# A change to a kernel

A Trainium2 kernel in Tile for eight cores. Each change is traced through the code before it is run; then its result is given, and at the end why.

## The inputs

From the reference program:

~~~python
D_MODEL = 1024
BATCH = 1
SEQ = 1024
DEPTH = 1
GDN_HEADS = 8
GDN_HEAD_DIM = 128
GDN_WIDTH = GDN_HEADS * GDN_HEAD_DIM
CONV_K = 5
GLA_HEADS = 4
GLA_KEY_DIM = D_MODEL // 2
GLA_VAL_DIM = D_MODEL
GLA_HEAD_K = GLA_KEY_DIM // GLA_HEADS
GLA_HEAD_V = GLA_VAL_DIM // GLA_HEADS
GLA_GATE_RANK = 16
GLA_GATE_NORMALIZER = 16.0
CHUNK = 64
NORM_EPS = 1e-6
IN_SIZES = [
    3 * GDN_WIDTH,
    GDN_WIDTH,
    GDN_HEADS,
    GDN_HEADS,
    GDN_HEADS,
    GDN_HEADS,
    GLA_KEY_DIM,
    GLA_KEY_DIM,
    GLA_VAL_DIM,
    GLA_VAL_DIM,
    GLA_GATE_RANK,
    GLA_GATE_RANK,
    D_MODEL,
    D_MODEL,
]
N_IN = int(sum(IN_SIZES))
IN_SPLITS = [int(s) for s in np.cumsum(IN_SIZES)[:-1]]
kernel_name = "bidir_gdn_gla_gated_hybrid"
_drawn_inputs = setup_float32
def setup_float32(seed: int = 0) -> dict:
    key = jax.random.key(0)
    ks = jax.random.split(key, 20)
    L, D = DEPTH, D_MODEL
    def nrm(k, shape, scale):
        return jax.random.normal(k, shape, jnp.float32) * scale
    def dt_bias(k):
        u = jax.random.uniform(k, (L, GDN_HEADS), jnp.float32)
        dt = jnp.exp(u * (math.log(0.1) - math.log(0.001)) + math.log(0.001))
        return dt + jnp.log(-jnp.expm1(-dt))
    def a_log(k):
        return jnp.log(jax.random.uniform(k, (L, GDN_HEADS), jnp.float32, 1.0, 16.0))
    return {
        "x": nrm(ks[0], (BATCH, SEQ, D), 1.0),
        "ln_pre_w": 1.0 + nrm(ks[1], (L, D), 0.02),
        "w_in": nrm(ks[2], (L, D, N_IN), D ** -0.5),
        "conv_w": nrm(ks[3], (L, CONV_K, 3 * GDN_WIDTH), CONV_K ** -0.5),
        "a_log_fwd": a_log(ks[4]),
        "a_log_bwd": a_log(ks[5]),
        "dt_bias_fwd": dt_bias(ks[6]),
        "dt_bias_bwd": dt_bias(ks[7]),
        "gdn_norm_w": 1.0 + nrm(ks[8], (L, GDN_HEAD_DIM), 0.02),
        "w_proj_gdn": nrm(ks[9], (L, GDN_WIDTH, D), GDN_WIDTH ** -0.5),
        "gk_w2_fwd": nrm(ks[10], (L, GLA_GATE_RANK, GLA_KEY_DIM), GLA_GATE_RANK ** -0.5),
        "gk_b2_fwd": nrm(ks[11], (L, GLA_KEY_DIM), 0.01),
        "gk_w2_bwd": nrm(ks[12], (L, GLA_GATE_RANK, GLA_KEY_DIM), GLA_GATE_RANK ** -0.5),
        "gk_b2_bwd": nrm(ks[13], (L, GLA_KEY_DIM), 0.01),
        "gla_norm_w": 1.0 + nrm(ks[14], (L, GLA_HEAD_V), 0.02),
        "w_proj_gla": nrm(ks[15], (L, GLA_VAL_DIM, D), GLA_VAL_DIM ** -0.5),
        "w_out": nrm(ks[16], (L, D, D), D ** -0.5),
        "ln_post_w": 1.0 + nrm(ks[17], (L, D), 0.02),
    }
def setup_float32(seed=0):
    import zlib
    import numpy as np
    out = dict(_drawn_inputs(seed))
    spreads = {}
    factors = {'gdn_norm_w': 21.851,
     'gk_b2_fwd': 25.664,
     'gk_b2_bwd': 26.59,
     'gla_norm_w': 23.866,
     'ln_post_w': 12.016}
    for name, (base, spread) in spreads.items():
        noise = np.random.default_rng([zlib.crc32(name.encode()), seed]).standard_normal(out[name].shape)
        drawn = base * np.exp(spread * noise) if base else spread * noise
        out[name] = __import__('jax').numpy.asarray(drawn.astype(out[name].dtype))
    for name, factor in factors.items():
        out[name] = (out[name] * factor).astype(out[name].dtype)
    return out
def setup_inputs():
    return {k: jnp.asarray(v).astype(jnp.bfloat16) for k, v in setup_float32(0).items()}
~~~

## The kernel

This version passes the check below.

~~~python
import numpy as np
import ml_dtypes
import concourse.bass as bass
import concourse.tile as tile
from concourse import mybir
from concourse.kernels.custom_comms.mesh import (
    tile_mesh_allgather_device,
    tile_mesh_alltoall_device,
)
BF = mybir.dt.bfloat16
F32 = mybir.dt.float32
ACT = mybir.ActivationFunctionType
ALU = mybir.AluOpType
EM40 = float(np.exp(-40.0))
GROUPS = [list(range(8))]
CORES = ("core_a", "core_b", "hbm")
HEADS = ("core_a", "core_b")
def input_shard_spec():
    return {
        "a_log_fwd": (None, CORES),
        "a_log_bwd": (None, CORES),
        "dt_bias_fwd": (None, CORES),
        "dt_bias_bwd": (None, CORES),
        "gk_w2_fwd": (None, None, HEADS),
        "gk_w2_bwd": (None, None, HEADS),
        "gk_b2_fwd": (None, HEADS),
        "gk_b2_bwd": (None, HEADS),
        "gla_norm_w": (None, "hbm"),
    }
def _constants():
    i = np.arange(128)
    le = (i[:, None] <= i[None, :]).astype(np.float32)
    ge = le.T
    gt = (i[:, None] > i[None, :]).astype(np.float32)
    lt = gt.T
    eye = np.eye(128, dtype=np.float32)
    one = np.ones((128, 128), np.float32)
    parts = {}
    cols = []
    at = 0
    def put(name, a):
        nonlocal at
        parts[name] = (at, a.shape[1])
        cols.append(a)
        at += a.shape[1]
    put("eye", eye)
    put("one", one)
    put("le", le)
    put("ge", ge)
    put("gt", gt)
    put("lt", lt)
    mid_f = (i < 64).astype(np.float32)[:, None]
    mid_b = (i >= 64).astype(np.float32)[:, None]
    z1 = np.zeros((128, 1))
    put("trif", np.concatenate([le - mid_f, mid_f, np.ones((128, 1)), 1 - mid_f, z1], 1) / 16)
    put("trib", np.concatenate([ge - mid_b, mid_b, np.ones((128, 1)), 1 - mid_b, z1], 1) / 16)
    put("mean", one / 128)
    put("epsq", one * 1.28e-4)
    c = np.arange(64)
    for k in range(7):
        s = 1 << k
        b, off = c // s, c % s
        put("cmf%d" % k, -((i // s)[:, None] == (2 * b + 1)[None, :]).astype(np.float32))
        put("cmb%d" % k, -((i // s)[:, None] == (2 * b)[None, :]).astype(np.float32))
    return np.concatenate(cols, 1).astype(ml_dtypes.bfloat16), parts
def kernel(tc, ins, outs):
    nc = tc.nc
    arr, parts = _constants()
    cdram = nc.inline_tensor(arr)
    spid = nc.sync.partition_id()
    vpid = nc.vector.partition_id()
    w_in = ins["w_in"]
    x = ins["x"]
    def sigmoid(dst, a, t):
        nc.scalar.activation(a, t, ACT.Exp, scale=-1.0)
        nc.scalar.activation(a, a, ACT.Ln, bias=1.0)
        nc.scalar.activation(dst, a, ACT.Exp, scale=-1.0)
    def after(later, earlier):
        tc.add_manual_dep(
            later.ins, earlier.ins.name,
            mybir.DependencyInfo(mybir.DependencyClass.NoSync, mybir.DependencyReason.DATA), reason="order",
        )
    with (
        tc.sbuf_pool(name="const", bufs=1) as cp,
        tc.sbuf_pool(name="big", bufs=4) as bp,
        tc.sbuf_pool(name="work", bufs=1) as wp,
        tc.sbuf_pool(name="tmp", bufs=2) as tp,
        tc.psum_pool(name="ps", bufs=2) as pp,
        tc.psum_pool(name="pl", bufs=3) as pl_,
        tc.psum_pool(name="pd", bufs=1) as pd_,
        tc.psum_pool(name="pg", bufs=2) as pg_,
    ):
        def ps(dt=F32, shape=None):
            return pp.tile(shape or [128, 512], dt, tag="ps", name="ps")
        def pd(dt=F32, shape=None):
            return pd_.tile(shape or [128, 512], dt, tag="pd", name="pd")
        def pg(dt=F32, shape=None):
            return pg_.tile(shape or [128, 512], dt, tag="pg", name="pg")
        def pl():
            return pl_.tile([128, 512], F32, tag="pl", name="pl")
        def W(name, shape, dt=BF, tag=None):
            return wp.tile(shape, dt, name=name, tag=tag or name)
        SLOT = {
            "diag": "s1", "KC": "s1", "AT": "s2", "gm": "s3", "aT": "s3", "DT": "s4", "ZT": "s4",
            "LT": "s5", "Sg": "s5", "qg": "s6", "kg": "s7", "at": "s8", "kgm": "s9", "gk": "s10", "Ssc": "s10",
            "qe": "s11", "hown": "a", "fin": "a", "ktok": "b", "mgT": "b", "sqk": "c", "oz": "c",
            "vT": "d", "rxa": "d", "qbT": "e", "rb": "e", "kbT": "f", "og": "f", "rT": "g",
        }
        def W4(name, shape):
            return wp.tile(shape, BF, name=name, tag=SLOT[name])
        def W2(name, shape):
            return wp.tile(shape, BF, name=name, tag=SLOT[name])
        def T2(name, shape=None, dt=F32):
            return tp.tile(shape or [128, 512], dt, name=name, tag="t2", bufs=3)
        def TF(name, shape=None, dt=F32):
            return tp.tile(shape or [128, 512], dt, name=name, tag="tf", bufs=3)
        def big(name):
            return bp.tile([128, 8, 1024], BF, name=name, tag="big")
        def f2(a):
            return a.rearrange("p a b -> p (a b)")
        def r4(a):
            return a.rearrange("p (a b) -> p a b", a=4)
        mm = nc.tensor.matmul
        NCST = arr.shape[1]
        cst = cp.tile([128, NCST], BF, name="cst")
        lrow = W("lrow", [8, 128])
        nc.gpsimd.dma_start(lrow[:], ins["ln_pre_w"][0].rearrange("(k p) -> k p", k=8))
        nc.gpsimd.dma_start(cst[:, 0:256], cdram[:, 0:256])
        wt = W("wt", [128, 8, 164])
        wab = W("wab", [128, 8, 32])
        nc.gpsimd.dma_start(wab[:], w_in[0, :, 4096:4128].rearrange("(k p) c -> p k c", p=128))
        nc.gpsimd.dma_start(wt[:, :, 128:160], w_in[0, :, 7200:7232].rearrange("(k p) c -> p k c", p=128))
        def C(name, lo=0, n=None):
            a, w = parts[name]
            return cst[:, a + lo : a + (w if n is None else lo + n)]
        def Cb(name, n):
            return C(name).unsqueeze(1).to_broadcast([128, n, parts[name][1]])
        eye = C("eye")
        nc.scalar.preload_act_table_set("natural_log_exp_and_others")
        x_sb = big("x_sb")
        xv = x[0].rearrange("(n p) d -> p n d", p=128)
        for lo, hi in ((0, 1), (1, 2), (2, 4), (4, 6)):
            nc.sync.dma_start(x_sb[:, lo:hi, :], xv[:, lo:hi, :])
        rows = W("rows", [32, 128])
        nc.vector.memset(rows[:], 0.0)
        wh = bp.tile([128, 8, 7, 128], BF, name="wh", tag="big")
        bases = [
            spid * 128, spid * 128 + 1024, spid * 128 + 2048, spid * 128 + 3072, spid * 128 + 6176,
            (spid // 2) * 128 + 4128, (spid // 2) * 128 + 4640,
        ]
        def load_wh(b):
            nc.sync.dma_start(
                wh[:, :, b, :], w_in[0, :, bass.ds(bases[b], 128)].rearrange("(k p) c -> p k c", p=128)
            )
        nc.sync.dma_start(
            wt[:, :, 0:128], w_in[0, :, bass.ds(spid * 128 + 5152, 128)].rearrange("(k p) c -> p k c", p=128)
        )
        nc.sync.dma_start(x_sb[:, 6:8, :], xv[:, 6:8, :])
        load_wh(1)
        for part in range(3):
            nc.sync.dma_start(
                rows[part * 5 : 5 + part * 5, :], ins["conv_w"][0, :, bass.ds(spid * 128 + part * 1024, 128)]
            )
        nc.sync.dma_start(cst[:, 256:], cdram[:, 256:])
        for b in (0, 2, 3, 4, 5, 6):
            load_wh(b)
        nc.gpsimd.dma_start(rows[15:16, :], ins["gdn_norm_w"][:, :])
        nc.gpsimd.dma_start(rows[16:17, :], ins["gla_norm_w"][:, :])
        srow = W("srow", [1, 4])
        for j, nm in enumerate(["dt_bias_fwd", "dt_bias_bwd", "a_log_fwd", "a_log_bwd"]):
            nc.gpsimd.dma_start(srow[:, j : j + 1], ins[nm][:, :])
        w2 = W("w2", [33, 256])
        nc.vector.memset(w2[:], 0.0)
        nc.gpsimd.dma_start(w2[0:16, 0:128], ins["gk_w2_fwd"][0])
        nc.gpsimd.dma_start(w2[16:32, 128:256], ins["gk_w2_bwd"][0])
        nc.gpsimd.dma_start(w2[32:33, 0:128], ins["gk_b2_fwd"][:, :])
        nc.gpsimd.dma_start(w2[32:33, 128:256], ins["gk_b2_bwd"][:, :])
        wpost = W("wpost", [128, 1024])
        nc.gpsimd.dma_start(wpost[:], ins["ln_post_w"][:, :].to_broadcast([128, 1024]))
        wz = T2("wz", [128, 512], BF)
        nc.vector.memset(wz[:], 0.0)
        t = pl()
        for _ in range(18):
            mm(t[:], wz[:, 0:128], wz[:], start=True, stop=True)
        ss = W("ss", [128, 8], F32)
        rs = W("rs", [128, 8], F32)
        hT = big("hT")
        lnw = W("lnw", [128, 8], F32)
        vtok = W("vtok", [128, 8, 128])
        rtok = W("rtok", [128, 8, 32])
        ab = W("ab", [128, 4, 8], F32)
        diag = W4("diag", [128, 15, 128])
        colT = W("colT", [128, 32], F32)
        u = wp.tile([128, 3, 1028], BF, name="u", tag="w6")
        nc.gpsimd.memset(u[:, :, 0:2], 0.0)
        nc.gpsimd.memset(u[:, :, 1026:1028], 0.0)
        for m in range(4):
            sl = slice(2 * m, 2 * m + 2)
            for n in range(2 * m, 2 * m + 2):
                junk = T2("junk", [128, 1024], BF)
                if n % 2 == 0:
                    nc.scalar.activation(junk[:], x_sb[:, n, :], ACT.Square, accum_out=ss[:, n : n + 1])
                else:
                    sqv = nc.vector.scalar_tensor_tensor(
                        junk[:], x_sb[:, n, :], 1.0, x_sb[:, n, :], op0=ALU.mult, op1=ALU.mult, accum_out=ss[:, n : n + 1]
                    )
            nc.scalar.activation(rs[:, sl], ss[:, sl], ACT.Ln, scale=1.0 / 1024, bias=1e-6)
            nc.scalar.activation(rs[:, sl], rs[:, sl], ACT.Exp, scale=-0.5)
            if m == 0:
                rp = ps(BF, [128, 1024])
                nc.tensor.transpose(rp[:, 0:8], lrow[:], eye[0:8, 0:8])
                lcp = nc.vector.tensor_copy(lnw[:], rp[:, 0:8])
                after(lcp, sqv)
            dg = tp.tile([128, 2, 128], BF, tag="dg", name="dg")
            for z in range(2):
                nc.vector.tensor_scalar(dg[:, z, :], eye, rs[:, 2 * m + z : 2 * m + z + 1], None, op0=ALU.mult)
            for k in range(0, 8, 2):
                tz = (pg, pd)[k // 2 % 2]()
                for kk in range(2):
                    for z in range(2):
                        mm(
                            tz[:, kk * 256 + z * 128 : kk * 256 + (z + 1) * 128],
                            x_sb[:, 2 * m + z, (k + kk) * 128 : (k + kk + 1) * 128], dg[:, z, :], start=True, stop=True,
                        )
                    dst = hT[:, k + kk, m * 256 : (m + 1) * 256]
                    src = tz[:, kk * 256 : (kk + 1) * 256]
                    if kk == 0:
                        hev = nc.vector.tensor_scalar(dst, src, lnw[:, k : k + 1], None, op0=ALU.mult)
                    else:
                        nc.scalar.activation(dst, src, ACT.Copy, scale=lnw[:, k + 1 : k + 2])
            if m == 0:
                wcp = nc.vector.tensor_copy(
                    wt[:, :, 160:164], wab[:].rearrange("p k (g h) -> p k g h", g=4)[:, :, :, bass.ds(vpid, 1)].squeeze(3)
                )
                after(wcp, hev)
            if m == 2:
                rp = ps(BF, [128, 1024])
                nc.tensor.transpose(rp[:, 0:32], rows[:], eye[0:32, 0:32])
                cev = nc.vector.tensor_copy(colT[:], rp[:, 0:32])
                after(cev, hev)
                for j in range(5, 10):
                    nc.vector.tensor_scalar(diag[:, j, :], eye, colT[:, j : j + 1], None, op0=ALU.mult)
            t = ps()
            for j in range(2):
                n = 2 * m + j
                for k in range(8):
                    mm(
                        t[:, j * 164 : j * 164 + 164], hT[:, k, n * 128 : (n + 1) * 128], wt[:, k, :],
                        start=(k == 0), stop=(k == 7),
                    )
            tv = t[:, 0:328].rearrange("p (n c) -> p n c", n=2)
            nc.vector.tensor_copy(ab[:, :, sl].rearrange("p g n -> p n g"), tv[:, :, 160:164])
            nc.vector.tensor_copy(rtok[:, sl, :], tv[:, :, 128:160])
            nc.scalar.activation(vtok[:, sl, :], tv[:, :, 0:128], ACT.Copy)
            t = pl()
            for k in range(8):
                mm(t[:, 0:256], wh[:, k, 1, :], hT[:, k, m * 256 : (m + 1) * 256], start=(k == 0), stop=(k == 7))
            nc.scalar.activation(u[:, 1, 2 + m * 256 : 258 + m * 256], t[:, 0:256], ACT.Copy)
        sp_ = ps()
        mm(sp_[:, 0:4], C("one")[0:1, :], srow[:], start=True, stop=True)
        sc = W("sc", [128, 4], F32)
        nc.vector.tensor_copy(sc[:], sp_[:, 0:4])
        nea = W("nea", [128, 2], F32)
        nc.scalar.activation(nea[:], sc[:, 2:4], ACT.Exp)
        nc.vector.tensor_scalar(nea[:], nea[:], -1.0, None, op0=ALU.mult)
        wga = big("wga")
        nc.sync.dma_start(wga[:], w_in[0, :, 7232:8256].rearrange("(k p) c -> p k c", p=128))
        hown = W2("hown", [128, 8, 128])
        nc.sync.dma_start(hown[:], hT[:, :, bass.ds(spid * 128, 128)])
        x_own = W("x_own", [128, 1024])
        nc.sync.dma_start(x_own[:], x[0, bass.ds(spid * 128, 128), :])
        wgb = big("wgb")
        nc.sync.dma_start(wgb[:], w_in[0, :, 8256:9280].rearrange("(k p) c -> p k c", p=128))
        def proj(b, half, pool):
            t = pool()
            for k in range(8):
                mm(t[:], wh[:, k, b, :], hT[:, k, half * 512 : (half + 1) * 512], start=(k == 0), stop=(k == 7))
            return t
        def uproj(b):
            for half in range(2):
                t = proj(b, half, ps)
                nc.scalar.activation(u[:, b, 2 + half * 512 : 2 + half * 512 + 512], t[:], ACT.Copy)
        gv = W("gv", [128, 4, 8], F32)
        for j in range(2):
            nc.vector.tensor_scalar(gv[:, j, :], ab[:, j, :], sc[:, j : j + 1], None, op0=ALU.add)
        nc.vector.tensor_scalar(gv[:, 2:4, :], ab[:, 2:4, :], -1.0, None, op0=ALU.mult)
        ga_ = W("ga_", [128, 4, 8], F32)
        nc.scalar.activation(ga_[:], gv[:], ACT.Abs)
        nc.scalar.activation(ga_[:], ga_[:], ACT.Exp, scale=-1.0)
        nc.scalar.activation(ga_[:], ga_[:], ACT.Ln, bias=1.0)
        nc.vector.scalar_tensor_tensor(ga_[:], gv[:], 0.0, ga_[:], op0=ALU.max, op1=ALU.add)
        gbf = W("gbf", [128, 2, 8])
        for j in range(2):
            nc.vector.tensor_scalar(gbf[:, j, :], ga_[:, j, :], nea[:, j : j + 1], None, op0=ALU.mult)
        beta = W("beta", [128, 2, 8], F32)
        nc.scalar.activation(beta[:], ga_[:, 2:4, :], ACT.Exp, scale=-1.0)
        kq = W("kq", [128, 8, 2, 128])
        vT = W2("vT", [128, 8, 128])
        def conv(b):
            for half in range(2):
                t = ps()
                for tap in range(5):
                    mm(
                        t[:], diag[:, b * 5 + tap, :], u[:, b, half * 512 + tap : half * 512 + tap + 512],
                        start=(tap == 0), stop=(tap == 4),
                    )
                hs = slice(4 * half, 4 * half + 4)
                th = T2("th")
                sigmoid(th[:], th[:], t[:])
                nc.vector.tensor_tensor(
                    kq[:, hs, 1 - b, :] if b < 2 else vT[:, hs, :], r4(th[:]), r4(t[:]), op=ALU.mult
                )
        conv(1)
        gf = W("gf", [128, 2, 8], F32)
        nc.vector.tensor_copy(gf[:], gbf[:])
        gm = W4("gm", [128, 2, 8, 128])
        nc.gpsimd.tensor_tensor(
            gm[:, 1, :, :], Cb("ge", 8), gf[:, 1, :].unsqueeze(2).to_broadcast([128, 8, 128]), op=ALU.mult
        )
        for n in range(8):
            nc.vector.tensor_scalar(gm[:, 0, n, :], C("le"), gf[:, 0, n : n + 1], None, op0=ALU.mult)
        t = ps()
        for d in range(2):
            for z, nm in enumerate((("le", "gt", "one"), ("ge", "lt", "one"))[d]):
                mm(t[:, (d * 3 + z) * 8 : (d * 3 + z) * 8 + 8], C(nm), gbf[:, d, :], start=True, stop=True)
        eG = W("eG", [128, 2, 3, 8], F32)
        nc.scalar.activation(eG[:].rearrange("p a b c -> p (a b c)"), t[:, 0:48], ACT.Exp)
        DT = W4("DT", [128, 2, 8, 128])
        grp = [(d, half) for half in range(2) for d in range(2)]
        for d, half in grp:
            hs = slice(4 * half, 4 * half + 4)
            t = ps()
            mm(t[:], C(("gt", "lt")[d]), f2(gm[:, d, hs, :]), start=True, stop=True)
            nc.scalar.activation(f2(DT[:, d, hs, :]), t[:], ACT.Exp)
        for j in (0, 1, 2, 3, 4, 10, 11, 12, 13, 14):
            nc.gpsimd.tensor_scalar(diag[:, j, :], eye, colT[:, j : j + 1], None, op0=ALU.mult)
        sqk = W2("sqk", [128, 8, 128])
        for half in range(2):
            hs = slice(4 * half, 4 * half + 4)
            nc.vector.tensor_tensor(sqk[:, hs, :], kq[:, hs, 0, :], kq[:, hs, 0, :], op=ALU.mult)
        t = ps()
        for n in range(8):
            mm(t[:, n : n + 1], sqk[:, n, :], C("one", 0, 1), start=True, stop=True)
        k2 = W("k2", [128, 8], F32)
        rk2 = W("rk2", [128, 8], F32)
        sk2 = W("sk2", [128, 8], F32)
        hp = W("hp", [128, 8], F32)
        nc.gpsimd.memset(hp[:], 0.5)
        nc.vector.tensor_scalar(k2[:], t[:, 0:8], 1e-6, None, op0=ALU.add)
        nc.vector.reciprocal(rk2[:], k2[:])
        nc.gpsimd.tensor_tensor(sk2[:], k2[:], hp[:], op=ALU.pow)
        c0 = W("c0", [128, 2, 8], F32)
        ck = W("ck", [128, 2, 8], F32)
        for d in range(2):
            nc.vector.tensor_tensor(c0[:, d, :], beta[:, d, :], rk2[:], op=ALU.mult)
            nc.vector.tensor_tensor(ck[:, d, :], c0[:, d, :], eG[:, d, 1, :], op=ALU.mult)
        for d, half in grp:
            for n in range(4 * half, 4 * half + 4):
                nc.vector.tensor_scalar(DT[:, d, n, :], DT[:, d, n, :], c0[:, d, n : n + 1], None, op0=ALU.mult)
        LT = W4("LT", [128, 2, 8, 128])
        for half in range(2):
            hs = slice(4 * half, 4 * half + 4)
            t = ps()
            for j in range(4):
                n = 4 * half + j
                mm(t[:, j * 128 : (j + 1) * 128], kq[:, n, 0, :], kq[:, n, 0, :], start=True, stop=True)
            for d in range(2):
                nc.vector.tensor_tensor(LT[:, d, hs, :], r4(t[:]), DT[:, d, hs, :], op=ALU.mult)
                nc.gpsimd.tensor_tensor(DT[:, d, hs, :], DT[:, d, hs, :], Cb(("le", "ge")[d], 4), op=ALU.mult)
        X = {}
        XT = {}
        for d, half in grp:
            X[d, half] = W("X%d%d" % (d, half), [128, 512])
            XT[d, half] = W("XT%d%d" % (d, half), [128, 512])
            nc.gpsimd.tensor_copy(r4(X[d, half][:]), Cb("eye", 4))
            nc.gpsimd.tensor_copy(r4(XT[d, half][:]), Cb("eye", 4))
        def zview(a, s):
            return a.rearrange("p (b z s) -> p z b s", z=2, s=s)
        def cview(a, s):
            return a.rearrange("p (b s) -> p b s", s=s)
        def level(k):
            s = 1 << k
            for half in range(2):
                tt = pl()
                T1s = []
                for d in range(2):
                    z = d
                    t = tt[:, d * 256 : d * 256 + 256]
                    Xa = X[d, half][:]
                    cm = C(("cmf%d", "cmb%d")[d] % k)
                    T1 = tp.tile([128, 512], BF, tag="T%d%d" % (d, half), name="T1")
                    nc.gpsimd.tensor_copy(r4(T1[:]), Cb("eye", 4))
                    T1s.append(T1)
                    T1z = zview(T1[:], s)[:, z]
                    for j in range(4):
                        mm(
                            cview(t[:, j * 64 : (j + 1) * 64], s), LT[:, d, 4 * half + j, :],
                            zview(Xa[:, j * 128 : (j + 1) * 128], s)[:, z], start=True, stop=True,
                        )
                    nc.vector.tensor_tensor(
                        T1z.rearrange("p (j b) s -> p j b s", j=4),
                        t.rearrange("p (j b s) -> p j b s", j=4, s=s),
                        cview(cm, s).unsqueeze(1).to_broadcast([128, 4, 64 // s, s]), op=ALU.mult,
                    )
                for d in range(2):
                    z, zo = d, 1 - d
                    Xa, XTa = X[d, half][:], XT[d, half][:]
                    T1 = T1s[d]
                    Xz = zview(Xa, s)[:, z]
                    T1z = zview(T1[:], s)[:, z]
                    tt = pl()
                    t, t2 = tt[:, 0:256], tt[:, 256:512]
                    if 0 < k < 6:
                        for j in range(4):
                            mm(
                                cview(t[:, j * 64 : (j + 1) * 64], s), XTa[:, j * 128 : (j + 1) * 128],
                                zview(T1[:, j * 128 : (j + 1) * 128], s)[:, z], start=True, stop=True,
                            )
                    XTz = zview(XTa, s)[:, zo]
                    for j in range(4):
                        mm(
                            cview(t2[:, j * 64 : (j + 1) * 64], s), T1[:, j * 128 : (j + 1) * 128],
                            zview(XTa[:, j * 128 : (j + 1) * 128], s)[:, zo], start=True, stop=True,
                        )
                    if k == 0:
                        nc.vector.tensor_tensor(Xz, T1z, Xz, op=ALU.add)
                    elif k < 6:
                        nc.vector.tensor_tensor(Xz, cview(t, s), Xz, op=ALU.add)
                    nc.scalar.activation(XTz, cview(t2, s), ACT.Copy)
        gz = W("gz", [128, 1024])
        zz = W("zz", [128, 1024])
        tga = W("tga", [128, 1024])
        tgb = W("tgb", [128, 1024])
        qbT = W2("qbT", [128, 8, 128])
        kbT = W2("kbT", [128, 8, 128])
        def qk_unit(b, half):
            hs = slice(4 * half, 4 * half + 4)
            t = proj(b, half, pd)
            dst, sc_ = ((qbT, 128.0**-0.5), (kbT, 1.0))[b - 5]
            nc.scalar.activation(f2(dst[:, hs, :]), t[:], ACT.Copy, scale=sc_)
        def silu_unit(b, half):
            dst, col = ((zz, 15), (gz, 16))[b - 3]
            t = proj(b, half, pd)
            th = TF("th")
            hs = slice(half * 512, half * 512 + 512)
            nc.vector.tensor_scalar(dst[:, hs], t[:], colT[:, col : col + 1], None, op0=ALU.mult)
            thb = tp.tile([128, 512], BF, tag="sqf", name="thb", bufs=1)
            sigmoid(thb[:], th[:], t[:])
            nc.vector.tensor_tensor(dst[:, hs], dst[:, hs], thb[:], op=ALU.mult)
        def gate_unit(wg, dst, half):
            t = pd()
            for j in range(4):
                c = half * 512 + j * 128
                for k in range(8):
                    mm(t[:, j * 128 : (j + 1) * 128], wg[:, k, c : c + 128], hown[:, k, :], start=(k == 0), stop=(k == 7))
            th = TF("th")
            sigmoid(dst[:, half * 512 : (half + 1) * 512], th[:], t[:])
        def gla_attn(d):
            tri = ("trif", "trib")[d]
            for half in range(2):
                t = pg()
                for j in range(4):
                    n = 4 * half + j
                    mm(
                        t[:, j * 128 : (j + 1) * 128], gk[:, n, d * 128 : (d + 1) * 128], C(tri, 0, 128),
                        start=True, stop=True,
                    )
                hs = slice(4 * half, 4 * half + 4)
                for dst, src, s in ((qg, qbT, 1.0), (kg, kbT, -1.0)):
                    e = tp.tile([128, 4, 128], BF, tag="eg", name="eg")
                    nc.scalar.activation(f2(e[:]), t[:], ACT.Exp, scale=s)
                    nc.vector.tensor_tensor(dst[:, d, hs, :], src[:, hs, :], e[:], op=ALU.mult)
            msk = ("le", "ge")[d]
            tz = pg(BF, [128, 1024])
            for n in range(8):
                nc.tensor.transpose(tz[:, n * 128 : (n + 1) * 128], kg[:, d, n, :], eye)
            nc.scalar.activation(f2(kgm[:, d, :, :]), tz[:], ACT.Copy)
            for half in range(2):
                t = pg()
                for j in range(4):
                    n = 4 * half + j
                    mm(t[:, j * 128 : (j + 1) * 128], kg[:, d, n, :], qg[:, d, n, :], start=True, stop=True)
                nc.vector.tensor_tensor(at[:, d, 4 * half : 4 * half + 4, :], r4(t[:]), Cb(msk, 4), op=ALU.mult)
        level(0)
        for half in range(2):
            for b in (5, 6):
                qk_unit(b, half)
        rT = W2("rT", [33, 1024])
        nc.gpsimd.memset(rT[32:33, :], 1.0)
        tz = pg(BF, [128, 1024])
        for n in range(8):
            nc.tensor.transpose(tz[0:32, n * 128 : (n + 1) * 128], rtok[:, n, :], eye)
        nc.vector.tensor_copy(rT[0:32, :], tz[0:32, :])
        gk = W4("gk", [128, 8, 256])
        for m in range(4):
            t = pg()
            for j in range(2):
                n = 2 * m + j
                mm(t[:, j * 256 : (j + 1) * 256], rT[:, n * 128 : (n + 1) * 128], w2[:], start=True, stop=True)
            a = TF("sp")
            nc.vector.tensor_scalar(a[:], t[:], -40.0, None, op0=ALU.max)
            nc.scalar.activation(a[:], a[:], ACT.Exp, scale=-1.0)
            nc.scalar.activation(a[:], a[:], ACT.Ln, bias=EM40, scale=EM40)
            nc.vector.scalar_tensor_tensor(
                f2(gk[:, 2 * m : 2 * m + 2, :]), t[:], -40.0, a[:], op0=ALU.min, op1=ALU.subtract
            )
        level(1)
        uproj(0)
        smp = pg()
        for d in range(2):
            tri = ("trif", "trib")[d]
            for n in range(8):
                mm(
                    smp[:, (d * 8 + n) * 4 : (d * 8 + n) * 4 + 4], gk[:, n, d * 128 : (d + 1) * 128], C(tri, 128, 4),
                    start=True, stop=True,
                )
        sm = W("sm", [128, 16, 4], F32)
        nc.vector.tensor_copy(f2(sm[:]), smp[:, 0:64])
        rr = W("rr", [128, 2, 8], F32)
        nc.gpsimd.memset(rr[:], 0.0)
        nc.vector.tensor_tensor(rr[:, 0, 0:7], sm[:, 1:8, 0], sm[:, 0:7, 2], op=ALU.add)
        nc.vector.tensor_tensor(rr[:, 1, 1:8], sm[:, 8:15, 0], sm[:, 9:16, 2], op=ALU.add)
        nc.scalar.activation(f2(rr[:]), f2(rr[:]), ACT.Exp)
        qg = W4("qg", [128, 2, 8, 128])
        kg = W4("kg", [128, 2, 8, 128])
        at = W4("at", [128, 2, 8, 128])
        kgm = W4("kgm", [128, 2, 8, 128])
        Ssc = W4("Ssc", [128, 2, 8, 128])
        level(2)
        conv(0)
        gla_attn(0)
        level(3)
        uproj(2)
        gla_attn(1)
        level(4)
        conv(2)
        qe = W4("qe", [128, 2, 8, 128])
        for d, half in grp:
            hs = slice(4 * half, 4 * half + 4)
            t = ps()
            mm(t[:], C("one"), f2(gm[:, d, hs, :]), start=True, stop=True)
            e = tp.tile([128, 4, 128], BF, tag="eg", name="eg")
            nc.scalar.activation(f2(e[:]), t[:], ACT.Exp)
            nc.gpsimd.tensor_tensor(qe[:, d, hs, :], kq[:, hs, 1, :], e[:], op=ALU.mult)
        level(5)
        sqq = W("sqq", [128, 8, 128])
        aT = W4("aT", [128, 2, 8, 128])
        ktok = W2("ktok", [128, 8, 128])
        VK = wp.tile([128, 8, 3, 128], BF, name="VK", tag="w6")
        KC = W4("KC", [128, 2, 8, 128])
        def prep():
            tz = ps(BF, [128, 1024])
            for n in range(8):
                nc.tensor.transpose(tz[:, n * 128 : (n + 1) * 128], kq[:, n, 0, :], eye)
            nc.scalar.activation(f2(ktok[:]), tz[:], ACT.Copy)
            for d in range(2):
                nc.gpsimd.tensor_tensor(
                    VK[:, :, 2 * d, :], ktok[:], eG[:, d, 0, :].unsqueeze(2).to_broadcast([128, 8, 128]), op=ALU.mult
                )
            tz = ps(BF, [128, 1024])
            for n in range(8):
                nc.tensor.transpose(tz[:, n * 128 : (n + 1) * 128], vT[:, n, :], eye)
            for n in range(8):
                nc.scalar.activation(VK[:, n, 1, :], tz[:, n * 128 : (n + 1) * 128], ACT.Copy, scale=sk2[:, n : n + 1])
            for d in range(2):
                nc.gpsimd.tensor_tensor(
                    KC[:, d, :, :], ktok[:], ck[:, d, :].unsqueeze(2).to_broadcast([128, 8, 128]), op=ALU.mult
                )
            for half in range(2):
                hs = slice(4 * half, 4 * half + 4)
                t = ps()
                for j in range(4):
                    n = 4 * half + j
                    mm(t[:, j * 128 : (j + 1) * 128], kq[:, n, 0, :], kq[:, n, 1, :], start=True, stop=True)
                for d in range(2):
                    nc.vector.tensor_tensor(aT[:, d, hs, :], r4(t[:]), DT[:, d, hs, :], op=ALU.mult)
                nc.gpsimd.tensor_tensor(sqq[:, hs, :], kq[:, hs, 1, :], kq[:, hs, 1, :], op=ALU.mult)
        prep()
        for i in range(7):
            for d in range(2):
                n = i if d == 0 else 7 - i
                nx = n + 1 if d == 0 else n - 1
                t = pg()
                mm(t[:, 0:128], kgm[:, d, n, :], vtok[:, n, :], start=True, stop=(i == 0))
                if i > 0:
                    mm(t[:, 0:128], eye, Ssc[:, d, n, :], start=False, stop=True)
                if d == 0:
                    nc.vector.tensor_scalar(Ssc[:, d, nx, :], t[:, 0:128], rr[:, d, n : n + 1], None, op0=ALU.mult)
                else:
                    nc.scalar.activation(Ssc[:, d, nx, :], t[:, 0:128], ACT.Copy, scale=rr[:, d, n : n + 1])
        level(6)
        UW = W("UW", [128, 2, 8, 256])
        AT = W4("AT", [128, 2, 8, 128])
        ZT = W4("ZT", [128, 2, 8, 128])
        Wm = lambda d, n: UW[:, d, n, 128 * d : 128 * d + 128]
        Um = lambda d, n: UW[:, d, n, 128 - 128 * d : 256 - 128 * d]
        for d, half in ((0, 0), (1, 1), (0, 1), (1, 0)):
            for m in range(2):
                t = ps()
                for j in range(2):
                    n = 4 * half + 2 * m + j
                    mm(
                        t[:, j * 256 : (j + 1) * 256], XT[d, half][:, (2 * m + j) * 128 : (2 * m + j + 1) * 128],
                        f2(VK[:, n, d : d + 2, :]), start=True, stop=True,
                    )
                n = 4 * half + 2 * m
                nc.scalar.activation(f2(UW[:, d, n : n + 2, :]), t[:], ACT.Copy)
            hs = slice(4 * half, 4 * half + 4)
            t = ps()
            for j in range(4):
                n = 4 * half + j
                mm(t[:, j * 128 : (j + 1) * 128], Wm(d, n), KC[:, d, n, :], start=True, stop=True)
            nc.scalar.activation(f2(AT[:, d, hs, :]), t[:], ACT.Copy, scale=-1.0)
        Sg = W4("Sg", [128, 2, 8, 128])
        def step(i, d):
            n = i if d == 0 else 7 - i
            nx = n + 1 if d == 0 else n - 1
            t = pl()
            mm(t[:, 0:128], KC[:, d, n, :], Um(d, n), start=True, stop=(i == 0))
            if i > 0:
                mm(t[:, 0:128], AT[:, d, n, :], Sg[:, d, n, :], start=False, stop=True)
            if i == 0:
                nc.vector.tensor_copy(Sg[:, d, nx, :], t[:, 0:128])
            else:
                nc.vector.scalar_tensor_tensor(
                    Sg[:, d, nx, :], Sg[:, d, n, :], eG[:, d, 2, n : n + 1], t[:, 0:128], op0=ALU.mult, op1=ALU.add
                )
        for i in range(7):
            for d in range(2):
                step(i, d)
        for d, half in ((0, 0), (1, 1), (0, 1), (1, 0)):
            hs = slice(4 * half, 4 * half + 4)
            t = ps()
            for j in range(4):
                n = 4 * half + j
                mm(t[:, j * 128 : (j + 1) * 128], Wm(d, n), aT[:, d, n, :], start=True, stop=True)
            nc.vector.tensor_tensor(ZT[:, d, hs, :], qe[:, d, hs, :], r4(t[:]), op=ALU.subtract)
        for b in (4, 3):
            for half in range(2):
                silu_unit(b, half)
        for wg, dst in ((wga, tga), (wgb, tgb)):
            for half in range(2):
                gate_unit(wg, dst, half)
        wpb = big("wpb")
        nc.sync.dma_start(wpb[:], ins["w_proj_gla"][0].rearrange("(k p) c -> p k c", p=128))
        wpa = big("wpa")
        nc.sync.dma_start(wpa[:], ins["w_proj_gdn"][0].rearrange("(k p) c -> p k c", p=128))
        wo = big("wo")
        nc.sync.dma_start(wo[:], ins["w_out"][0].rearrange("(k p) c -> p k c", p=128))
        og = W2("og", [128, 8, 128])
        ssr = W("ssr", [1, 8, 128], tag="g")
        for half in range(2):
            o = pg()
            for j in range(4):
                n = 4 * half + j
                l_ = [(vtok[:, n, :], at[:, 0, n, :]), (vtok[:, n, :], at[:, 1, n, :])]
                if n > 0:
                    l_.append((Ssc[:, 0, n, :], qg[:, 0, n, :]))
                if n < 7:
                    l_.append((Ssc[:, 1, n, :], qg[:, 1, n, :]))
                for z, (l, r) in enumerate(l_):
                    mm(o[:, j * 128 : (j + 1) * 128], l, r, start=(z == 0), stop=(z == len(l_) - 1))
            sq = tp.tile([128, 512], BF, tag="sqf", name="sqf", bufs=1)
            nc.scalar.activation(sq[:], o[:], ACT.Square)
            nc.vector.tensor_tensor(
                f2(og[:, 4 * half : 4 * half + 4, :]), o[:], gz[:, half * 512 : half * 512 + 512], op=ALU.mult
            )
            t = pg()
            mm(t[0:1, :], C("one", 0, 1), sq[:], start=True, stop=True)
            nc.vector.tensor_copy(f2(ssr[:, 4 * half : 4 * half + 4, :]), t[0:1, :])
        rxb = W("rxb", [128, 8, 128])
        rxs = W("rxs", [1, 8, 128], tag="wt")
        tile_mesh_alltoall_device(tc, rxs[:], ssr[:], replica_groups=GROUPS)
        tile_mesh_alltoall_device(tc, rxb[:], og[:], replica_groups=GROUPS)
        oz = W2("oz", [128, 8, 128])
        for cs in ((2, 3, 4, 5), (0, 1, 6, 7)):
            o = ps()
            for j, n in enumerate(cs):
                l_ = [(Um(0, n), aT[:, 0, n, :]), (Um(1, n), aT[:, 1, n, :])]
                if n > 0:
                    l_.append((Sg[:, 0, n, :], ZT[:, 0, n, :]))
                if n < 7:
                    l_.append((Sg[:, 1, n, :], ZT[:, 1, n, :]))
                for z, (l, r) in enumerate(l_):
                    mm(o[:, j * 128 : (j + 1) * 128], l, r, start=(z == 0), stop=(z == len(l_) - 1))
            sq = tp.tile([128, 512], BF, tag="sq", name="sq")
            nc.scalar.activation(sq[:], o[:], ACT.Square)
            t = pl()
            for z in range(2):
                zs = slice(z * 256, z * 256 + 256)
                n = cs[2 * z]
                mm(t[:, zs], C("epsq"), f2(sqq[:, n : n + 2, :]), start=True, stop=False)
                mm(t[:, zs], C("mean"), sq[:, zs], start=False, stop=True)
            f = T2("f")
            nc.scalar.activation(f[:], t[:], ACT.Ln, bias=1.28e-10)
            fb = tp.tile([128, 512], BF, tag="f2", name="f2")
            nc.scalar.activation(fb[:], f[:], ACT.Exp, scale=-0.5)
            for z in range(2):
                zs = slice(z * 256, z * 256 + 256)
                n = cs[2 * z]
                nc.vector.tensor_tensor(fb[:, zs], fb[:, zs], zz[:, n * 128 : n * 128 + 256], op=ALU.mult)
                nc.vector.tensor_tensor(f2(oz[:, n : n + 2, :]), o[:, zs], fb[:, zs], op=ALU.mult)
        rxa = W2("rxa", [128, 8, 128])
        tile_mesh_alltoall_device(tc, rxa[:], oz[:], replica_groups=GROUPS)
        t = pg()
        rv = rxs[:].rearrange("p (h z) t -> p z h t", z=2)
        for z in range(2):
            mm(t[:], C("one")[0:1, :], rv[:, z, :, :], start=(z == 0), stop=(z == 1))
        f = TF("f")
        nc.scalar.activation(f[:], t[:], ACT.Ln, scale=1.0 / 256, bias=1e-6)
        fb = tp.tile([128, 512], BF, tag="f2f", name="f2f", bufs=1)
        nc.scalar.activation(fb[:], f[:], ACT.Exp, scale=-0.5)
        rb = W2("rb", [128, 8, 128])
        rbv = rb[:].rearrange("p (h z) t -> p z h t", z=2)
        rxv = rxb[:].rearrange("p (h z) t -> p z h t", z=2)
        for z in range(2):
            nc.vector.tensor_tensor(rbv[:, z], rxv[:, z], r4(fb[:]), op=ALU.mult)
        m1 = W("m1", [128, 1024], F32, tag="s6")
        for half in range(2):
            hs = slice(half * 512, half * 512 + 512)
            t = pg()
            for j in range(4):
                c = half * 512 + j * 128
                for k in range(8):
                    mm(t[:, j * 128 : (j + 1) * 128], wpb[:, k, c : c + 128], rb[:, k, :], start=(k == 0), stop=(k == 7))
            nc.vector.tensor_tensor(m1[:, hs], tgb[:, hs], t[:], op=ALU.mult)
        mgT = W2("mgT", [128, 8, 128])
        for half in range(2):
            hs = slice(half * 512, half * 512 + 512)
            t = ps()
            for j in range(4):
                c = half * 512 + j * 128
                for k in range(8):
                    mm(t[:, j * 128 : (j + 1) * 128], wpa[:, k, c : c + 128], rxa[:, k, :], start=(k == 0), stop=(k == 7))
            m2 = T2("m2")
            for z in range(2):
                zs = slice(z * 256, z * 256 + 256)
                c = half * 512 + z * 256
                nc.vector.tensor_tensor(m2[:, zs], tga[:, c : c + 256], t[:, zs], op=ALU.mult)
                nc.vector.tensor_tensor(
                    f2(mgT[:, 4 * half + 2 * z : 4 * half + 2 * z + 2, :]), m2[:, zs], m1[:, c : c + 256], op=ALU.add
                )
        po = [ps(), ps()]
        s2 = W("s2", [128, 2], F32)
        pw = [T2("pw"), T2("pw")]
        for half in range(2):
            hs = slice(half * 512, half * 512 + 512)
            for k in range(8):
                mm(po[half][:], mgT[:, k, :], wo[:, k, hs], start=(k == 0), stop=(k == 7))
            junk = T2("junk", [128, 1024], BF)
            nc.scalar.activation(junk[:, 0:512], po[half][:], ACT.Square, accum_out=s2[:, half : half + 1])
            nc.vector.tensor_tensor(pw[half][:], po[half][:], wpost[:, hs], op=ALU.mult)
        r2 = W("r2", [128, 1], F32)
        nc.vector.tensor_tensor(r2[:], s2[:, 0:1], s2[:, 1:2], op=ALU.add)
        nc.scalar.activation(r2[:], r2[:], ACT.Ln, scale=1.0 / 1024, bias=1e-6)
        nc.scalar.activation(r2[:], r2[:], ACT.Exp, scale=-0.5)
        fin = W2("fin", [128, 1024])
        for h, lo, hi in ((0, 0, 512), (1, 0, 192)):
            nc.vector.scalar_tensor_tensor(
                fin[:, h * 512 + lo : h * 512 + hi], pw[h][:, lo:hi], r2[:], x_own[:, h * 512 + lo : h * 512 + hi],
                op0=ALU.mult, op1=ALU.add,
            )
        nc.scalar.activation(pw[1][:, 192:], pw[1][:, 192:], ACT.Copy, scale=r2[:])
        nc.gpsimd.tensor_tensor(fin[:, 704:], pw[1][:, 192:], x_own[:, 704:], op=ALU.add)
        every = big("every")
        tile_mesh_allgather_device(tc, every[:], fin[:], "R p f -> S p R f", replica_groups=GROUPS)
        nc.sync.dma_start(outs[0][0].rearrange("(r p) f -> p r f", p=128), every[:])
~~~

## The check

Each version is built for the chip and then run in the instruction-level simulator with its race detector on. The run must end, and the outputs must be finite and agree with the reference within bounds. A version can fail by a data race, a semaphore race, a deadlock, NaN or inf, wrong values, a read of memory that it has not written, or a refusal by the build. The simulator fills memory that was never written with NaN and refuses most reads of bytes that still belong to an earlier tile. Tile gives a tile its slot at its first write; tiles of one tag take their slots in the order in which the code first writes them, while other ready work may be reordered; a deadlock over slots is found when the kernel is built.

## Change 1, to the kernel above

~~~diff
--- before.py
+++ after.py
@@ -4,8 +4,14 @@
 import concourse.tile as tile
 from concourse import mybir
 from concourse.kernels.custom_comms.mesh import (
-    tile_mesh_allgather_device,
     tile_mesh_alltoall_device,
+)
+from concourse.kernels.custom_comms.operand import DstId, remote_transfer
+from concourse.libnrt import (
+    TRN2_NUM_CORES_PER_NODE,
+    PhysicalAddress,
+    get_dma_mask_from_physical,
+    logical_to_physical_core_id,
 )
 BF = mybir.dt.bfloat16
 F32 = mybir.dt.float32
@@ -763,5 +769,24 @@
         nc.scalar.activation(pw[1][:, 192:], pw[1][:, 192:], ACT.Copy, scale=r2[:])
         nc.gpsimd.tensor_tensor(fin[:, 704:], pw[1][:, 192:], x_own[:, 704:], op=ALU.add)
         every = big("every")
-        tile_mesh_allgather_device(tc, every[:], fin[:], "R p f -> S p R f", replica_groups=GROUPS)
-        nc.sync.dma_start(outs[0][0].rearrange("(r p) f -> p r f", p=128), every[:])
+        with tc.collective(replica_groups=GROUPS, shared_outs=[every[:]], sems=1) as cc:
+            for arm in tc.SwitchCoreId([mybir.EngineType.Pool], n=4 * TRN2_NUM_CORES_PER_NODE):
+                rank = arm.logical % 8
+                chip = arm.logical - rank
+                phys = [
+                    logical_to_physical_core_id(chip + r, arm.node_id_4 & 1, trn_type="TRN2") for r in range(8)
+                ]
+                masks = [get_dma_mask_from_physical(q, phys[0]) for q in phys]
+                to = PhysicalAddress.from_phys(phys[0])
+                cc.remote_dma_fused(
+                    [
+                        remote_transfer(
+                            dst_ids=[DstId(rid=to.rid, pnc=to.pnc)], dma_engine_mask=masks[rank],
+                            remote_sem=cc.sems[0].sem, src=fin[:], dst=every[:, rank, :],
+                        )
+                    ]
+                )
+                if rank == 0:
+                    cc.wait_inc(cc.sems[0], sum(bin(q).count("1") for q in masks), acquire=[every[:]])
+        with tc.If(spid < 1):
+            nc.sync.dma_start(outs[0][0].rearrange("(r p) f -> p r f", p=128), every[:])
~~~

### Trace

1. Hunks in order.
 - Imports: `tile_mesh_allgather_device` goes. `DstId`, `remote_transfer`, `TRN2_NUM_CORES_PER_NODE`, `PhysicalAddress`, `get_dma_mask_from_physical` and `logical_to_physical_core_id` come in.
 - Tail: the allgather of `fin` into `every` is replaced by a `tc.collective` with one semaphore. Each core sends `fin[:]` to `every[:, rank, :]` of one destination, `phys[0]`.
 - The `wait_inc` sits under `if rank == 0`.
 - The store to `outs[0]` sits under `tc.If(spid < 1)`. Buffers touched are `fin` (tag "a"), `every` (tag "big"), `cc.sems[0]` and `outs[0]`.

2. Names. The removed import had one use, at the tail, and that use is removed. `tile_mesh_alltoall_device` stays imported for its three calls. Every added name is imported or bound before use: `arm`, `rank`, `chip`, `phys`, `masks`, `to`. `tc.If` and `mybir` are already reachable.

3. Shapes. `fin` is [128, 1024] bf16, 2048 bytes per partition. `every` is [128, 8, 1024], so `every[:, rank, :]` is [128, 1024] with a contiguous last dimension.
 - Rank 0 fills bytes 0 to 2047 of each partition of the destination tile, rank 3 fills 6144 to 8191, rank 7 fills 14336 to 16383.
 - The eight slices are disjoint and cover the tile. Both sides carry bf16, so there is no cast, and the partitions come from dim 0 on both sides.

4. Which core writes which slice? `rank = arm.logical % 8` runs 0 to 7 inside a chip and `chip` is the base. For logical 0, `phys` lists cores 0 to 7 and `to` is core 0; for logical 5, `rank` is 5, `chip` is 0 and `to` is again core 0. All eight senders share one destination, and the slice follows the sender. `x_own` and `hown` use `spid` for the same row block, and the store's `(r p)` puts slice r at rows 128r. This matches if partition id and logical id agree within the group; how they are numbered is not printed.

5. Semaphore count. Rank 0 waits for `sum(bin(q).count("1") for q in masks)`, the number of engines in all eight masks. Sender r uses `masks[rank]`, the same list entry.
 - Can the wait pass before a slice has landed? Only the complete sum meets it if each engine posts one increment, so no missing engine can be made up for by another. The Trainium skill says each participating engine's last descriptor is an ordered +1 that lands after that engine's data, and that only the full count means all data landed.
 - That statement is about ordinary DMAs; the internals of `remote_dma_fused` are left out. On the printed lines the arithmetic agrees, including rank 0's transfer to itself.

6. Slot of `every`. Tiles of tag "big" are first written in the order x_sb, wh, hT, wga, wgb, wpb, wpa, wo, every, over 4 slots, with the slot reused according to release. Could a sender write core 0's slot while an earlier tile there is still read? `shared_outs=[every[:]]` declares the destination to the collective, the place where the receiver's readiness is bound. The handshake inside it is not printed, and no printed line shows it missing.

7. Source lifetime. `fin` is written by two vector instructions covering columns 0 to 511 and 512 to 703, then by GpSimd for 704 to 1023. Together that is 1024 columns without a gap. `src=fin[:]` reads all of it, so Tile orders the send after the three writes. No later tile takes tag "a".

8. Wait on ranks 1 to 7. No core sends to their `every`, so their semaphore gets no data increments, and they skip the `wait_inc`. Nothing there waits on an increment that never comes. The removed allgather also gave those cores a receive wait; its only reader was the store, which is now conditional.

9. Read of `every`. Under `tc.If(spid < 1)` the body runs only on partition id 0. There `acquire=[every[:]]` puts the wait before the read. On cores 1 to 7 the unwritten tile is not read at run time, so the branch itself closes a read of unwritten memory. `spid` comes from `nc.sync.partition_id()` and the branch body is a sync DMA, so the register belongs to the engine that uses it.

10. Output on the other cores. Before, every core ran the store of all 1024 rows to its `outs[0]`. Now only core 0 does, and no other line in the kernel writes `outs[0]`. Is there one shared output or one per core?
 - The printed kernel has `input_shard_spec` and nothing that shards or shares the output.
 - The earlier form gathered to all eight cores and stored eight full copies with no ordering between cores. That fits eight separate copies better than one buffer with eight unordered writers.
 - With separate copies, cores 1 to 7 end with `outs[0]` exactly as allocated. The simulator fills unwritten memory with NaN, and the check asks that outputs be finite.

11. How the check collects the eight copies is left out. If it takes only core 0's copy, steps 3 to 9 leave a complete result and nothing fails. If it looks at each copy, seven hold NaN on every schedule.

12. Weighing. The send, the counting and the guarded read are consistent, and the riskiest new access, core 0's read of `every`, is closed by the `wait_inc` with `acquire=[every[:]]`. What remains is the missing store on cores 1 to 7. It does not depend on timing, and it would be met when outputs are examined. The forecast leans to NaN in an output, with a pass close behind should only the first core's copy count.

Verdict before the run: it produces NaN or inf (chance of passing: 46 in 100).

### Result

The version passed the check.

## Why change 1 passed

A near version read memory that it had not written, or went out of bounds:

~~~text
concourse.bass_interp.WorkerFailure: Worker process crashed during simulation: 6 (exit code 1)
Worker 6 raised RuntimeError: Attempt to read data for sbuf tensor every_2235 (id: 189) accessed memory that's potentially conflicting with
- wgb_494 (line 124, id: 44)
~~~

From that version to this one:

~~~diff
--- before.py
+++ after.py
@@ -789,3 +789,4 @@
                 if rank == 0:
                     cc.wait_inc(cc.sems[0], sum(bin(q).count("1") for q in masks), acquire=[every[:]])
-        nc.sync.dma_start(outs[0][0].rearrange("(r p) f -> p r f", p=128), every[:])
+        with tc.If(spid < 1):
+            nc.sync.dma_start(outs[0][0].rearrange("(r p) f -> p r f", p=128), every[:])
~~~

The easiest place to break was the final read of `every`. All eight cores send `fin[:]` with `dst=every[:, rank, :]` to one destination, `phys[0]`, so only core 0's `every` is filled. On the other seven cores nothing writes that tile.

The near version stored `every[:]` on every core. Worker 6 then failed: the read of `every_2235` touched bytes "potentially conflicting with" `wgb_494`. `every` and `wgb` share tag "big" with four slots, so on core 5 the slot still held `wgb`'s bytes. The rule comes from the check: most reads of bytes that still belong to an earlier tile are refused. `with tc.If(spid < 1):` is the only differing line that matters; it leaves the read to partition id 0.

On that core `cc.wait_inc(cc.sems[0], sum(...), acquire=[every[:]])` guards the read. The call only declares a count, and later accesses of `every` wait for it. The store comes after the join, so it waits for the largest count over the arms, which is rank 0's sum of bits over the eight `masks`. The eight slices of 2048 bytes fill 16384 bytes per partition, so no part is left unwritten.

The pass also shows that stores from cores 1 to 7 are not needed by this check. Likely only the first core's result is compared, or the output is shared; no printed line says which.

On a chip. No chip run of this version is shown, and a pass in the simulator leaves that open.

The trace in hindsight. Step 12 went wrong. Step 10 took the earlier unconditional store, `nc.sync.dma_start(outs[0][0]...)`, as evidence for eight separate outputs, and step 12 turned that into a forecast of NaN met on seven of them. That was an inference about the check, with no line behind it; step 11 admitted that the collection was not known, yet the forecast still leaned to NaN in an output. In the printed code, the single destination `phys[0]`, the wait under `if rank == 0` and the store under `spid < 1` agree with one another in making core 0 the only holder of the result. They do not by themselves show how the output is compared.

Step 8 is imprecise: the cores that skip `wait_inc` are padded by the join up to the largest count, so a dependent after the join is governed there too. Its conclusion, that those cores do not hang, holds. Step 5 writes as if rank 0 itself waits at `wait_inc`; the call is a declaration, and that core's later accesses of `every` wait for the count. Step 9 was right that `acquire=[every[:]]` puts the wait before the read, and that the branch keeps cores 1 to 7 from reading the unwritten tile.

To carry over. When an allgather becomes a gather to one core, check that each later read of the destination runs only on that core, and do not forecast a fault from the other cores' missing output stores unless a printed line shows that their copies are compared.
